# A change to a kernel

A Trainium2 kernel in raw Bass. Each change is traced through the code before it is run; then its result is given, and at the end why.

## The inputs

From the reference program:

~~~python
D_MODEL = 1024
BATCH = 1
SEQ = 1024
DEPTH = 2
N_ATTN_HEADS = 4
QK_NOPE_DIM = 128
QK_ROPE_DIM = 64
QK_HEAD_DIM = QK_NOPE_DIM + QK_ROPE_DIM
V_HEAD_DIM = 128
Q_RANK = 256
KV_RANK = 128
ATTN_WIDTH = N_ATTN_HEADS * V_HEAD_DIM
ROPE_THETA = 10000.0
Q_BLOCK = 128
CONV_CH = 512
CONV_WIDTH = 31
CONV_PAD = CONV_WIDTH // 2
D_MIX = ATTN_WIDTH + CONV_CH
IN_WIDTH = Q_RANK + KV_RANK + QK_ROPE_DIM + 2 * CONV_CH
N_EXPERTS = 16
CAPACITY_FACTOR = 2
EXPERT_FF = 1024
N_MOD = 6
EPS = 1e-6
DEPTH_2 = 1
HG_HEADS = 4
HG_KDIM = 128
HG_VDIM = 128
HG_WIDTH = HG_HEADS * HG_KDIM
CHUNK = 32
LRU_WIDTH = 512
LRU_BLOCKS = 8
LRU_BLOCK_DIM = LRU_WIDTH // LRU_BLOCKS
CONV_WIDTH_2 = 4
LRU_C = 8.0
D_MIX_2 = HG_WIDTH + LRU_WIDTH
D_IN = 4 * HG_WIDTH + 2 * LRU_WIDTH
D_FF = -(-8 * D_MODEL // (3 * 256)) * 256
_drawn_inputs = setup_inputs
def setup_inputs(seed=0):
    out = dict(first_inputs(seed))
    for name, value in second_inputs(seed + 1).items():
        if name != "x":
            out[name + "_2"] = value
    return out
def setup_inputs(seed=0):
    import zlib
    import numpy as np
    out = dict(_drawn_inputs(seed))
    spreads = {}
    factors = {'norm1_g': 4.03,
     'b_ada': 3.274,
     'q_latent_g': 8.0,
     'kv_latent_g': 4.405,
     'q_head_g': 8.0,
     'k_head_g': 8.0,
     'conv_b': 6.992,
     'conv_norm_g': 3.014,
     'conv_norm_b': 8.0,
     'norm2_g': 2.926,
     'mix_norm_w_2': 3.621,
     'hg_norm_w_2': 24.519,
     'lru_ba_2': 47.559,
     'lru_bx_2': 29.464,
     'ffn_norm_w_2': 13.245,
     'final_norm_w_2': 7.475,
     'conv_b_2': 4.688}
    for name, (base, spread) in spreads.items():
        noise = np.random.default_rng([zlib.crc32(name.encode()), seed]).standard_normal(out[name].shape)
        drawn = base * np.exp(spread * noise) if base else spread * noise
        out[name] = __import__('jax').numpy.asarray(drawn.astype(out[name].dtype))
    for name, factor in factors.items():
        out[name] = (out[name] * factor).astype(out[name].dtype)
    return out
~~~

## The kernel

This version passes the check below. Parts that the changes do not touch are left out, as marked.

~~~python
from contextlib import ExitStack, contextmanager
import numpy as np
import concourse.bass as bass
from concourse import mybir
F32 = mybir.dt.float32
F32R = mybir.dt.float32r
I32 = mybir.dt.int32
U32 = mybir.dt.uint32
ALU = mybir.AluOpType
ACT = mybir.ActivationFunctionType
AX = mybir.AxisListType
P = 128
S = 1024
D = 1024
DT = D // P
TB = S // P
HALF = 512
EPS = 1e-6
DEPTH = 2
# ... lines 20 to 38 left out
EXPERTS = 16
CAP = 2 * S // EXPERTS
# ... lines 41 to 46 left out
N_MOD = 6
# ... lines 48 to 51 left out
NEXT_RING = 4
# ... lines 53 to 80 left out
for _name, _n in (("ident", P), ("ones", P), ("turn", P), ("causal", P),
                  ("inv_freq", 1), ("sel", 11 * 2 * HEADS), ("flip", P)):
# ... lines 83 to 92 left out
    def wait(self, n=None):
        self.eng.wait_ge(self.sem, self.base + (self.n if n is None else n))
    def step(self, ins):
        self.inc(ins)
        self.wait()
# ... lines 98 to 107 stand in the diff
        @contextmanager
        def own_semaphores():
            before, home = set(sem_names), sem_home[0]
            with ExitStack() as mine:
                sem_home[0] = mine
                yield
                with nc.Block() as block:
# ... lines 115 to 121 stand in the diff
                        for at in range(1, len(own) + 1):
                            if at == len(own) or own[at] != own[at - 1] + 1:
                                pool.sem_clear(range(own[first], own[at - 1] + 1))
                                first = at
            sem_home[0] = home
        psum = top.enter_context(nc.psum_tensor("psum", [P, 8, HALF], F32))
        def bank(i):
            return psum[:, i, :]
        def banks(i):
            return psum[:, i:i + 2, :].rearrange("p a b -> p (a b)")
# ... lines 132 to 134 left out
        const = sb("const", [P, CC["flip"][0]])
# ... lines 136 to 139 left out
        first_only = top.enter_context(ExitStack())
# ... lines 141 to 143 left out
        flip = sb("flip", [P, P], F32, first_only)
        mod = sb("mod", [P, 2, DT], F32, first_only)
        b_ada = sb("b_ada", [P, DEPTH, N_MOD, DT], F32, first_only)
# ... lines 147 to 150 left out
        ident, ones, turn = cc("ident"), cc("ones"), cc("turn")
        ones_col = const[:, CC["ones"][0]:CC["ones"][0] + 1]
        def block_of(t):
            return slice(t * P, (t + 1) * P) if isinstance(t, int) else bass.ds(t * P, P)
# ... lines 155 to 162 left out
        def load_first(sp, tiles, n):
            return sp.dma_start(first_w[:].rearrange("p b k m -> p b (k m)"), tiles[bass.ds(n, 2)].rearrange("b p n -> p b n"))
        def setup():
            with ExitStack() as ctx:
# ... lines 167 to 171 left out
                mod_rows = sb("ada_rows", [P, HALF], F32, ctx)
# ... lines 173 to 182 left out
                cols_bank = 1
                def mod_row(c, half):
                    row = 32 * (2 * c + half)
                    return psum[row:row + 1, 6 - 2 * c + half, :]
                with nc.Block() as block:
                    @block.sync
                    def _(sp):
# ... lines 190 to 194 left out
                        sp.dma_start(const[:], A["consts"][:, 0:CC["flip"][0]]).then_inc(small_in, 16)
# ... lines 196 to 199 left out
                        sp.dma_start(flip[:], A["consts"][:, CC["flip"][0]:N_CONST]).then_inc(more_in, 16)
                        sp.dma_start(b_ada[:].rearrange("p l n j -> p (l n j)"), A["b_ada_cols"]).then_inc(more_in, 16)
# ... lines 202 to 206 left out
                    def _(pool):
                        pool.memset(mod_rows[:], 0.0).then_inc(zeroed, 1)
                        pool.memset(zero_row[:], 0.0).then_inc(zeroed, 1)
                    @block.tensor
                    def _(pe):
                        pe.wait_ge(c_ready, 1)
                        for at, (c, n) in enumerate(order):
# ... lines 214 to 220 left out
                            if at == 3:
                                pe.wait_ge(sq_added, DT - 1)
                                column_sums(pe, psum[:, 0, 0:TB], (sq_sum[:],)).then_inc(summed, 1)
# ... lines 224 to 227 left out
                        for j in range(DT // 2):
                            mm = pe.transpose(psum[:, cols_bank, j * P:(j + 1) * P], mod_rows[:, j * P:(j + 1) * P], ident)
                        mm.then_inc(turned, 1)
                    @block.scalar
                    def _(act):
# ... lines 233 to 242 left out
                        act.activation(root[:], psum[:, 0, 0:TB], ACT.Sqrt, bias=EPS, scale=1.0 / D).then_inc(rooted, 1)
# ... lines 244 to 246 left out
                        for c in (1, 0):
                            act.wait_ge(multiplied, 2 - c)
                            act.copy(mod_rows[64 * c:64 * c + 1, :], mod_row(c, 0)).then_inc(rows_taken, 1)
                    @block.vector
                    def _(dve):
# ... lines 252 to 279 left out
                        for c in (1, 0):
                            dve.wait_ge(multiplied, 2 - c)
                            dve.tensor_copy(mod_rows[64 * c + 32:64 * c + 33, :], mod_row(c, 1)).then_inc(rows_taken, 1)
                        dve.wait_ge(more_in, 48)
                        dve.wait_ge(turned, 1)
                        dve.tensor_tensor(mod[:].rearrange("p c (h j) -> p (c h) j", h=2), turned_rows(cols_bank),
                                          b_ada[:, 0, 0:2, :].rearrange("p c (h j) -> p (c h) j", h=2), ALU.add).then_inc(added, 1)
        def half_of(n):
            return slice(n * HALF, (n + 1) * HALF)
        def turned_rows(n):
            return bank(n).rearrange("p (j g z) -> p g j z", g=4, z=32)[:, :, :, 0]
# ... lines 291 to 296 left out
        def spread_columns(pe, out, cols):
            for b in range(TB):
                mm = pe.transpose(out[:, b * P:(b + 1) * P], cols[:, b:b + 1].to_broadcast([P, P]), ident)
# ... lines 300 to 328 left out
        def stream_tiles(sp, tiles, w, pairs, between=None):
# ... lines 330 to 334 left out
            with sp.Fori(2, pairs) as i:
# ... lines 336 to 358 left out
        def split_lo_tiles(pool, w, pairs):
            with pool.Fori(1, pairs) as i:
# ... lines 361 to 365 left out
        def split_tiles(pool, w, pairs):
            for b in range(2):
                pool.sem_inc(w["split"][b], 1)
            with pool.Fori(1, pairs) as i:
# ... lines 370 to 383 left out
        def linear(pe, x_hi, x_lo, K, w, pairs, inputs, between=None, after=()):
# ... lines 385 to 401 left out
            def run(first, end):
                with pe.Fori(first, end) as i:
# ... lines 404 to 416 left out
        def tile_of(t):
            return lambda n: t[bass.ds(n, 1)].rearrange("a p (k m) -> p (a k) m", m=P)
        def layer(l):
            with ExitStack() as ctx:
# ... lines 421 to 427 left out
                with ExitStack() as mixing:
                    mixing.enter_context(own_semaphores())
                    mix = sb("mix", [P, DT, S], F32, mixing)
                    with ExitStack() as before:
                        y = sb("y", [P, CT, YW], F32, before)
                        latents = before.enter_context(ExitStack())
# ... lines 434 to 465 left out
        def project(l, lcols, modl, gain, lc, shift, lat, y, mix, q):
            with ExitStack() as ctx:
# ... lines 468 to 479 left out
                lat_sums = psum[:, 6, 0:2 * TB]
                conv_pairs, kv_pair, q_pair, pairs = (0, 1, 4, 5), 2, 3, IN_TILES // 2
                with nc.Block() as block:
                    @block.sync
                    def _(sp):
# ... lines 485 to 488 left out
                        for name, at in (("w_uq", q["w_uq"]), ("w_uk", q["w_k"])):
                            sp.dma_start(at, A[name][bass.ds(l, 1)].rearrange("a p n -> p (a n)")).then_inc(next_in, 16)
# ... lines 491 to 545 left out
                    def _(dve):
                        dve.sem_inc(read[1], 1)
                        dve.tensor_copy(modl[:, 0:2, :], mod[:]).then_inc(gains, 1)
# ... lines 549 to 634 left out
        def heads(l, lc, lat, q, y, mix):
# ... lines 636 to 639 left out
            with ExitStack() as ctx:
# ... lines 641 to 667 left out
                with nc.Block() as block:
                    @block.sync
                    def _(sp):
                        sp.dma_start(w_v, A["w_uv"][bass.ds(l, 1)].rearrange("a p n -> p (a n)")).then_inc(w_in, 16)
                        with sp.Fori(0, TB) as i:
                            sp.dma_start(moe_rows[bass.ds(i * P, P), :], zero_row[:]).then_inc(zeroed, 16)
# ... lines 674 to 693 left out
                    def _(act):
# ... lines 695 to 722 left out
                        act.wait_ge(back, 1)
# ... lines 724 to 802 left out
                    def _(pe):
# ... lines 804 to 869 left out
                        mm.then_inc(back, 1)
# ... lines 871 to 897 left out
        def attend(l, lc, y, mix, q):
            q_nope, q_rope, v = q["q_nope"], q["q_rope"], q["v"]
            k_hi, k_lo, k_parts = q["k_hi"], q["k_lo"], q["k_parts"]
            with ExitStack() as ctx:
# ... lines 902 to 927 left out
                with nc.Block() as block:
                    @block.sync
                    def _(sp):
                        sp.dma_start(first_out_tile(), tile_of(A["w_out"])(l * DT)).then_inc(next_in, 16)
                        with sp.Fori(0, last_blk) as blk:
                            nxt = blk + 1
                            for pair in range(HEADS // 2):
                                sp.wait_ge(staged[pair], 4 * blk + 4)
                                load_rope(sp, q, pair, bass.ds(nxt * P, P), rope_loaded)
# ... lines 937 to 940 left out
                    def _(pool):
# ... lines 942 to 956 left out
                        with pool.Fori(0, last_blk) as blk:
                            nxt = blk + 1
                            pool.wait_ge(conv_step, n_conv * blk + 1)
                            pool.tensor_copy(taps[:], lc("conv_w")[:, bass.ds(n_conv * blk + first_tap, n_conv)]).then_inc(taps_in, 1)
                            for pair in range(HEADS // 2):
                                pool.wait_ge(scores_done, HEADS * blk + 2 * pair + 2)
                                stage(pair, blk + 2, bass.ds(nxt * P, P))
                    @block.tensor
                    def _(pe):
# ... lines 966 to 978 left out
                        def turn_probs(slot, g, first_bank=4):
                            pe.wait_ge(probs_done, g + 1)
                            for b in range(2):
                                if first_bank == 4:
                                    pe.wait_ge(copied[b], g + 1)
                                for t in range(TB // 2):
                                    k = b * (TB // 2) + t
                                    mm = pe.transpose(psum[:, first_bank + b, t * P:(t + 1) * P], probs[:, slot, k * P:(k + 1) * P], ident)
                                mm.then_inc(turned[b], 1)
                        def outputs(h, slot, g, blk):
                            pe.wait_ge(out_copied[slot], 2 * blk + h // 2 + 1)
                            for k in range(TB):
                                if k % (TB // 2) == 0:
                                    pe.wait_ge(copied[k // (TB // 2)], g + 2)
                                mm = pe.matmul(psum[:, 6 + slot, 0:P], v[:, k, h * VD:(h + 1) * VD], probs_t[:, slot, k, :],
                                               start=k == 0, stop=k == TB - 1)
                            mm.then_inc(pv_done[slot], 1)
                        with pe.Fori(0, last_blk) as blk:
# ... lines 997 to 1015 left out
                    def _(act):
# ... lines 1017 to 1025 left out
                        def copies(h, slot, g, blk, first_bank=4):
                            act.wait_ge(pv_done[slot], 2 * blk + h // 2 + 1)
                            for b in range(2):
                                act.wait_ge(turned[b], g + 1)
                                act.copy(probs_t[:, slot, b * (TB // 2):(b + 1) * (TB // 2), :],
                                         psum[:, first_bank + b, :].rearrange("p (t m) -> p t m", m=P)).then_inc(copied[b], 1)
                        def output(h, slot, blk):
                            act.wait_ge(pv_done[slot], 2 * blk + h // 2 + 2)
                            act.copy(mix[:, h, block_of(blk)], psum[:, 6 + slot, 0:P]).then_inc(out_copied[slot], 1)
                        with act.Fori(0, last_blk) as blk:
                            for h in range(HEADS):
                                g = HEADS * blk + h
                                copies(h, h % 2, g, blk)
                                exps((h + 2) % HEADS, h % 2, g + 2, bass.ds(blk if h < 2 else blk + 1, 1))
# ... lines 1040 to 1050 left out
                    def _(dve):
# ... lines 1052 to 1063 left out
                        def conv_tap(blk, t):
# ... lines 1065 to 1070 left out
                            else:
                                src, tap = y[:, CT - 1, bass.ds(n_conv * blk + t, S)], taps[:, t:t + 1]
# ... lines 1073 to 1083 left out
                        with dve.Fori(0, last_blk) as blk:
                            dve.wait_ge(taps_in, blk + 1)
                            dve.wait_ge(conv_step, n_conv * blk + 1)
                            for h in range(HEADS):
# ... lines 1088 to 1091 left out
                                maxima((h + 2) % HEADS, slot, g + 2, bass.ds(blk if h < 2 else blk + 1, 1))
# ... lines 1093 to 1108 left out
        def conv_norm_and_mix(l, lc, mix, gate, modl):
            with ExitStack() as ctx:
# ... lines 1111 to 1130 left out
                mod_psum = psum[:, 7, 0:LATE_CHUNKS * DT]
                ada_in = [sem(f"lo_ada_in{i}") for i in range(LATE_RING)]
                ada_used, reduced, mods_done = sem("lo_ada_used"), sem("lo_reduced"), sem("lo_mods_done")
# ... lines 1134 to 1138 left out
                with nc.Block() as block:
                    @block.sync
                    def _(sp):
# ... lines 1142 to 1145 left out
                        def load_ada(first, end):
                            for q in range(first, end):
                                if q >= LATE_RING:
                                    sp.wait_ge(ada_used, q - LATE_RING + 1)
                                else:
                                    sp.wait_ge(lo_done, q + 1)
                                chunk, k = divmod(q, DT)
                                row = (l * N_MOD + 2 + chunk) * DT + k
                                sp.dma_start(mix[:, q % LATE_RING, :], A["w_ada"][bass.ds(row, 1)].rearrange("a p m -> p (a m)")).then_inc(
                                    ada_in[q % LATE_RING], 16)
                        for n in range(1, LO_BUFS):
                            load_tile(n)
                        load_ada(0, LATE_RING)
                        for n in range(LO_BUFS, 2 * LO_BUFS):
                            load_tile(n)
                        load_ada(LATE_RING, LATE_RING + before_add)
                        load_tile(2 * LO_BUFS)
                        load_ada(LATE_RING + before_add, LATE_RING + ends[1])
                        load_tile(2 * LO_BUFS + 1)
                        load_ada(LATE_RING + ends[1], n_steps)
                    @block.tensor
                    def _(pe):
                        def reduce_mod(c):
                            pe.wait_ge(ada_used, (c + 1) * DT)
# ... lines 1170 to 1208 left out
                    def _(dve):
# ... lines 1210 to 1222 left out
                        def mod_steps(first, end):
                            for q in range(first, end):
                                chunk, k = divmod(q, DT)
                                dve.wait_ge(ada_in[q % LATE_RING], 16 * (q // LATE_RING + 1))
                                if k:
                                    dve.wait_ge(ada_used, q)
                                elif chunk >= 2:
                                    dve.wait_ge(reduced, chunk - 1)
                                mod_product(dve, mod_acc[chunk % 2], mix[:, q % LATE_RING, :], k).then_inc(ada_used, 1)
# ... lines 1232 to 1257 left out
                        dve.tensor_tensor(gate, mod_psum[:, 0:DT], b_ada[:, bass.ds(l, 1), 2, :].rearrange("p l j -> p (l j)"),
# ... lines 1259 to 1281 left out
                        dve.tensor_tensor(modl[:, 3:N_MOD, :], mod_psum[:, DT:4 * DT].rearrange("p (n j) -> p n j", j=DT),
                                          b_ada[:, bass.ds(l, 1), 3:N_MOD, :].rearrange("p l n j -> p (l n) j"), ALU.add).then_inc(mods_done, 1)
# ... lines 1284 to 1327 left out
        def mix_out(tag, tiles, rows, back):
            with ExitStack() as ctx:
# ... lines 1330 to 1334 left out
                with nc.Block() as block:
                    @block.sync
                    def _(sp):
                        def x_back_in():
                            sp.wait_ge(lo_done, DT // 2)
                            back(sp, 0, DT // 2).then_inc(x_back, 16)
                        back(sp, DT // 2, DT).then_inc(x_back, 16)
# ... lines 1342 to 1396 left out
        def experts_part(l, lc, modl, gain, shift, gate):
            with ExitStack() as ctx:
                slots = sb("slots", [P, EXPERTS], U32, ctx)
                slot_gate = sb("slot_gate", [P, EXPERTS], F32, ctx)
                token = sb("slot_token", [P, EXPERTS], F32, ctx)
# ... lines 1402 to 1417 left out
        def route(l, lc, modl, gain, shift, slots, slot_gate, token, pieces):
            load_piece, raw, hi, lo, loaded, w_hi, w_lo = pieces
            with ExitStack() as ctx:
                h = sb("rt_h", [P, DT, S], F32, ctx)
                rows = sb("rt_rows", [P, 2, D], F32, ctx)
# ... lines 1423 to 1429 stand in the diff
                aff = sb("aff", [P, TB, EXPERTS], F32, ctx)
                stat = sb("rt_stat", [P, 3, TB], F32, ctx)
                assert CAP == P and S // 2 == HALF
                halves = sb("rt_halves", [P, TB // 2, 2, EXPERTS], F32, ctx)
                aff_t = sq_sum[0:2 * EXPERTS, 0:HALF]
                best, place, place_f = (sq_sum[0:2 * EXPERTS, HALF + n * CAP:HALF + (n + 1) * CAP] for n in range(3))
                place = place.bitcast(U32)
                chosen = sb("chosen", [P, 2, 2, EXPERTS], F32, ctx)
                pick = sb("rt_pick", [P, 2, EXPERTS], F32, ctx)
                gains = sem("rt_gains")
                names = ("w_in", "scaled", "h_ready", "logits", "logit_copied", "turned", "soft", "exp_done", "aff_done",
                         "aff_turned", "aff_copied", "step", "place_done", "back", "chosen", "flipped", "slots_done")
                (w_in, scaled, h_ready, logits, logit_copied, turned, soft, exp_done, aff_done, aff_turned, aff_copied, step,
                 place_done, back, chosen_done, flipped, slots_done) = [sem("rt_" + n) for n in names]
# ... lines 1444 to 1446 left out
                ada_in = [sem(f"rt_ada_in{i}") for i in range(NEXT_RING)]
                ada_used, row_taken, mod_turned, mod_done = [sem("rt_" + n) for n in (
                    "ada_used", "mod_row_taken", "mod_turned", "mod_done")]
                mod_bank, cols_bank, back_psum = 5, 1, psum[:, 5, 0:4 * EXPERTS]
                flip_psum = psum[:, 4, 0:4 * EXPERTS].rearrange("p (a b e) -> p a b e", a=2, b=2)
                turned_logits = psum[:, 4, 0:HALF // 2].rearrange("p (b x) -> p b x", b=TB // 2)
                soft_psum = psum[:, 4, 0:HALF // 2].rearrange("p (b h z e) -> p h b z e", b=TB // 2, h=2, e=EXPERTS)[:, :, :, 0, :]
# ... lines 1454 to 1458 left out
                with nc.Block() as block:
                    @block.sync
                    def _(sp):
                        sp.dma_start(w_r[:], A["w_router"][bass.ds(l, 1)].rearrange("a (k p) e -> p (a k) e", p=P)).then_inc(w_in, 16)
                        def load_ada(first, end):
                            for q in range(first, end):
                                if q >= NEXT_RING:
                                    sp.wait_ge(ada_used, q - NEXT_RING + 1)
                                row = nxt * N_MOD * DT + q
                                sp.dma_start(ada[q % NEXT_RING][:], A["w_ada"][bass.ds(row, 1)].rearrange("a p m -> p (a m)")).then_inc(
# ... lines 1469 to 1482 stand in the diff
                    def _(act):
                        act.wait_ge(gains, 2)
                        for k in range(DT):
                            act.wait_ge(scaled, k + 1)
                            act.activation(h[:, k, :], h[:, k, :], ACT.Identity, scale=gain[:, 1, k:k + 1],
# ... lines 1488 to 1493 left out
                        act.copy(aff_t, bank(0)[0:2 * EXPERTS, :]).then_inc(aff_copied, 1)
                        for j in range(SPLIT_EARLY):
                            act.wait_ge(loaded[j], 16)
                            act.copy(hi[j][:], raw[j][:]).then_inc(w_hi, 1)
                        for blk in range(TB):
                            b = blk % 2
                            act.wait_ge(row_turned[b], blk // 2 + 1)
# ... lines 1501 to 1508 stand in the diff
                    def _(dve):
                        dve.tensor_scalar(gain[:, 1, :], modl[:, 4, :], 1.0, None, ALU.add).then_inc(gains, 1)
                        dve.wait_ge(gains, 1)
                        dve.tensor_tensor(gain[:, 1, :], gain[:, 1, :], lc("norm2"), ALU.mult).then_inc(gains, 1)
# ... lines 1513 to 1519 left out
                        dve.tensor_tensor(aff_halves, soft_psum, by_half(stat[:, 0, :]).unsqueeze(3).to_broadcast(
                            [P, 2, TB // 2, EXPERTS]), ALU.subtract).then_inc(soft, 1)
# ... lines 1522 to 1526 left out
                        for half in range(2):
                            blocks = slice(half * TB // 2, (half + 1) * TB // 2)
                            dve.tensor_tensor(halves[:, :, half, :], aff[:, blocks, :], stat[:, 2, blocks].unsqueeze(2).to_broadcast(
                                [P, TB // 2, EXPERTS]), ALU.mult).then_inc(aff_done, 1)
                        dve.wait_ge(aff_copied, 1)
                        ch = Chain(dve, step)
                        for r in range(CAP // 8):
                            at = slice(8 * r, 8 * r + 8)
                            ch.step(dve.max(best[:, at], aff_t))
                            ch.step(dve.max_index(place[:, at], best[:, at], aff_t))
                            ch.step(dve.match_replace(aff_t, best[:, at], aff_t, -1.0))
                        dve.tensor_copy(place_f, place).then_inc(place_done, 1)
                        dve.wait_ge(back, 1)
                        dve.tensor_copy(chosen[:].rearrange("p a b e -> p (a b e)"), back_psum).then_inc(chosen_done, 1)
                        dve.wait_ge(flipped, 1)
                        first, take = (pick[:, i, :] for i in range(2))
                        dve.tensor_tensor(slot_gate[:], chosen[:, 1, 0, :], flip_psum[:, 1, 1, :], ALU.max).then_inc(slots_done, 1)
                        ch.step(dve.tensor_tensor(first, chosen[:, 1, 0, :], flip_psum[:, 1, 1, :], ALU.is_ge))
                        ch.step(dve.tensor_scalar(token[:], flip_psum[:, 0, 1, :], float(HALF), None, ALU.add))
                        ch.step(dve.tensor_tensor(take, chosen[:, 0, 0, :], token[:], ALU.subtract))
# ... lines 1547 to 1556 stand in the diff
                            c, k = divmod(q, DT)
                            pe.wait_ge(ada_in[q % NEXT_RING], 16 * (q // NEXT_RING + 1))
                            for half in range(2):
                                mm = pe.matmul(bank(mod_bank)[mod_row(c, half), :], c_act[:, k:k + 1],
                                               ada[q % NEXT_RING][:, half_of(half)], start=k == 0, stop=k == DT - 1)
                            mm.then_inc(ada_used, 1)
# ... lines 1563 to 1565 left out
                            for half in range(2):
                                mm = pe.matmul(bank(half)[logit_rows[half], :], w_r[:, k, :], h[:, k, half_of(half)],
                                               start=k == 0, stop=k == DT - 1)
                        mm.then_inc(logits, 1)
                        pe.wait_ge(logit_copied, 2)
# ... lines 1571 to 1577 stand in the diff
                            mm = pe.transpose(bank(0)[0:2 * EXPERTS, b * P:(b + 1) * P], halves[:, b, :, :].rearrange("p h e -> p (h e)"),
                                              ident)
                        mm.then_inc(aff_turned, 1)
                        for blk in range(TB):
                            b = blk % 2
                            if blk >= 2:
                                pe.wait_ge(row_copied[b], blk // 2)
# ... lines 1585 to 1593 stand in the diff
                        pe.transpose(back_psum[:, 2 * EXPERTS:4 * EXPERTS], best, both).then_inc(back, 1)
# ... lines 1595 to 1603 stand in the diff
                return sp.dma_start(buf[:], one.rearrange("a p (k n) -> p (a k) n", n=HALF))
            return load
        def run_experts(l, slots, slot_gate, token, gate, pieces):
            _, raw, hi, lo, loaded, w_hi, w_lo = pieces
            with ExitStack() as ctx:
# ... lines 1609 to 1624 left out
                last = EXPERTS - 1
# ... lines 1626 to 1642 left out
                with nc.Block() as block:
                    @block.sync
                    def _(sp):
                        sp.wait_ge(gathered, 16)
                        sp.dma_start(lcols[:], A["layer_cols"][bass.ds((l + 1) % DEPTH, 1)].rearrange("a p n -> p (a n)")).then_inc(next_in, 16)
# ... lines 1648 to 1650 left out
                        with sp.Fori(1, last) as e:
# ... lines 1652 to 1660 left out
                        sp.wait_ge(w_lo, PIECES * EXPERTS)
# ... lines 1662 to 1664 left out
                    def _(pool):
                        def gather(e, count):
                            pool.tensor_copy(idx_in[:], slots[:, bass.ds(e, 1)]).then_inc(idx_in_done, 1)
                            pool.wait_ge(idx_in_done, 1)
                            pool.wait_ge(idx_in_done, count)
                            pool.indirect_dma_start(xe[:], None, h2_rows, bass.IndirectOffsetOnAxis(ap=idx_in[:, 0:1], axis=0)).then_inc(gathered, 16)
                        def scatter(e, count, written, left):
                            pool.tensor_copy(idx_out[:], slots[:, bass.ds(e, 1)]).then_inc(idx_out_done, 1)
# ... lines 1673 to 1675 left out
                            pool.indirect_dma_start(moe_rows, bass.IndirectOffsetOnAxis(ap=idx_out[:, 0:1], axis=0), ye[:], None,
# ... lines 1677 to 1684 left out
                        with pool.Fori(0, EXPERTS - 2) as e:
# ... lines 1686 to 1692 left out
                    def _(pe):
                        def turn_rows(e):
                            pe.wait_ge(gathered, 16 * e + 16)
                            for b in range(2):
                                for k in range(4):
                                    mm = pe.transpose(psum[:, turn_bank[b], k * P:(k + 1) * P], xe[:, (4 * b + k) * P:(4 * b + k + 1) * P], ident)
                                mm.then_inc(xe_turned, 1)
                        def turn_hidden(e, f):
                            pe.wait_ge(hid_done, 2 * e + f + 1)
                            for k in range(4):
                                mm = pe.transpose(psum[:, hid_bank[f], k * P:(k + 1) * P], hid[:, f, k * P:(k + 1) * P], ident)
# ... lines 1704 to 1734 left out
                        def sum_rows(n):
                            if n >= len(sum_banks):
                                pe.wait_ge(x_added, n - len(sum_banks) + 1)
                            for t in range(TB):
                                if n == 0 and t % 2 == 0:
                                    pe.wait_ge(sums_in[t // 2], 16)
                                pe.matmul(banks(sum_banks[n % 3])[:, t * P:(t + 1) * P], sums[t // 2][:, t % 2, n * P:(n + 1) * P], ident,
# ... lines 1742 to 1751 left out
                        with pe.Fori(0, last) as e:
# ... lines 1753 to 1775 left out
                    def _(act):
# ... lines 1777 to 1792 left out
                        def output(e):
                            act.wait_ge(w_used, PIECES * e + PIECES)
                            act.wait_ge(ye_free, e + 1)
                            for o in range(2):
                                act.activation(ye[:, o * HALF:(o + 1) * HALF], bank(6 + o), ACT.Copy,
                                               scale=slot_gate[:, bass.ds(e, 1)]).then_inc(ye_done, 1)
# ... lines 1799 to 1818 left out
                        with act.Fori(0, last) as e:
                            expert(e, True)
                        expert(last, False)
                        act.wait_ge(w_used, PIECES * EXPERTS)
# ... lines 1823 to 1837 left out
                    def _(dve):
# ... lines 1839 to 1873 left out
                        with dve.Fori(0, last) as e:
# ... lines 1875 to 1929 left out
        def project2(mix, qfg, xc, lru, v, kd, last, s2):
            q, f, g = (qfg[:, i, :, :] for i in range(3))
            with ExitStack() as ctx:
# ... lines 1933 to 1956 left out
                with nc.Block() as block:
                    @block.sync
                    def _(sp):
                        tiles = tile_of(A["w_in"])
                        stream_tiles(sp, lambda n: tiles(n + DEPTH * IN_TILES), w, n_pairs, lambda: sp.dma_start(
# ... lines 1962 to 2043 left out
                    def _(dve):
# ... lines 2045 to 2092 left out
                        def convolve(j):
# ... lines 2094 to 2099 left out
                            for back in range(LTAPS):
                                n = j * LTAPS + LTAPS - 1 - back
                                tap = cw[:, n:n + 1]
                                if back == 0:
                                    ins = dve.tensor_scalar(xc[:, j, :], raw_x, tap, cb[:, j:j + 1], ALU.mult, ALU.add)
                                else:
                                    dve.wait_ge(conv, LTAPS * j + back)
                                    ins = dve.scalar_tensor_tensor(out=xc[:, j, back:], in0=raw_x[:, 0:S - back], scalar=tap,
# ... lines 2108 to 2174 left out
        def mixers(qfg, v, kd, last, s2):
            q, ks, g = (qfg[:, i, :, :] for i in range(3))
            out = kd
            with ExitStack() as ctx:
# ... lines 2179 to 2200 left out
                def head(i, h):
                    return psum[:, i, h * P:(h + 1) * P]
# ... lines 2203 to 2223 left out
                with nc.Block() as block:
# ... lines 2225 to 2242 left out
                    def _(pe):
                        def scores_of(t):
# ... lines 2245 to 2249 left out
                            for h in range(HG):
                                for part in range(2):
                                    first = part * P // 2
                                    rows, cols = slice(first, first + CHUNK), slice(first + CHUNK, first + 2 * CHUNK)
                                    pe.matmul(psum[rows, b, h * P + cols.start:h * P + cols.stop],
                                              ks[:, h, t * P + rows.start:t * P + rows.stop], q[:, h, t * P + cols.start:t * P + cols.stop],
                                              start=True, stop=True, tile_position=(0, first))
                        def far_scores(t):
                            b = score_banks[t % 2]
                            wait_staged(pe, t, 3)
                            for h in range(HG):
                                mm = pe.matmul(psum[0:P // 2, b, h * P + P // 2:(h + 1) * P], km[:, t % 2, h, :], qm[:, t % 2, h, :],
                                               start=True, stop=True, tile_position=(0, 0))
                            mm.then_inc(scores, 1)
                        def turn_values(t):
                            if t >= 1:
                                pe.wait_ge(v_copied, t)
                            for h in range(HG):
                                mm = pe.transpose(head(v_bank, h), v[:, h, block_of(t)], ident)
                            mm.then_inc(v_turned, 1)
                        def turn_keys(t):
# ... lines 2271 to 2273 left out
                            for h in range(HG):
                                mm = pe.transpose(head(ke_bank, h), ke[:, t % 2, h, :], ident)
# ... lines 2276 to 2408 left out
        def feed_forward(gain):
# ... lines 2410 to 2412 left out
            with ExitStack() as ctx:
# ... lines 2414 to 2430 left out
                with nc.Block() as block:
                    @block.sync
                    def _(sp):
# ... lines 2434 to 2439 left out
                        def load_down(g):
                            sp.wait_ge(wd_split, 2 * g + 1)
                            sp.dma_start(wd_raw[:], A["w_down_2"][bass.ds(g * G * P, G * P), :].rearrange(
                                "(k p) n -> p k n", p=P)).then_inc(wd_loaded, 16)
                        load_up(0, range(1, G))
                        with sp.Fori(0, groups - 1) as g:
# ... lines 2446 to 2449 left out
                    def _(pool):
# ... lines 2451 to 2466 left out
                        with pool.Fori(0, groups - 1) as g:
# ... lines 2468 to 2479 left out
                    def _(pe):
# ... lines 2481 to 2521 left out
                        with pe.Fori(0, groups - 1) as g:
                            up(g + 1)
                            down(g, lambda part, j: part[:, bass.ds(G * (g % 2) + j, 1), :].rearrange("p a s -> p (a s)"), 2 * g + 3,
# ... lines 2525 to 2536 left out
                    def _(act):
# ... lines 2538 to 2552 left out
                        with act.Fori(0, groups) as g:
                            gates(g, lambda part, j: part[:, bass.ds(G * (g % 2) + j, 1), :].rearrange("p a s -> p (a s)"))
# ... lines 2555 to 2566 left out
                    def _(dve):
# ... lines 2568 to 2604 left out
                        slot = lambda g: lambda part, j: part[:, bass.ds(G * (g % 2) + j, 1), :].rearrange("p a s -> p (a s)")
                        hidden(0, lambda part, j: part[:, j, :])
                        with dve.Fori(0, groups - 1) as g:
# ... lines 2608 to 2615 left out
        def final_norm(out, gain):
            with ExitStack() as ctx:
                res = sb("res", [P, DT, S], F32, ctx)
                scaled, stored = sem("fn_scaled"), sem("fn_stored")
                with nc.Block() as block:
# ... lines 2621 to 2623 left out
                    @block.sync
                    def _(sp):
                        for k in range(DT):
                            sp.wait_ge(scaled, k + 1)
                            sp.dma_start(out[k * P:(k + 1) * P, :], res[:, k, :]).then_inc(stored, 16)
# ... lines 2629 to 2636 stand in the diff
def host_arrays(inputs):
    f = {n: np.asarray(a) for n, a in inputs.items()}
    def cols(v, rows=P):
        v = np.asarray(v)
        return np.ascontiguousarray(v.reshape(-1, rows).T)
    def tiles(w):
        k, n = w.shape
        return np.ascontiguousarray(w.reshape(k // P, P, n // P, P).transpose(2, 1, 0, 3).reshape(n // P, P, k))
    def expert_weights(gate, up, down):
        n = gate.shape[0]
# ... lines 2647 to 2652 left out
    for l in range(DEPTH):
# ... lines 2654 to 2686 left out
    consts[:, CC["ident"][0]:CC["ident"][1]] = np.eye(P)
    consts[:, CC["flip"][0]:CC["flip"][1]] = np.eye(P)[::-1]
# ... lines 2689 to 2704 left out
    return {
        "x_t": np.ascontiguousarray(f["x"][0].T), "c_cols": cols(f["c"][0]), "consts": consts,
        "positions": np.ascontiguousarray(f["positions"]), "token_row": np.arange(S, dtype=np.float32).reshape(1, S),
        "b_ada_cols": cols(f["b_ada"]),
        "w_ada": np.ascontiguousarray(f["w_ada"].reshape(DEPTH, DT, P, N_MOD, D).transpose(0, 3, 1, 2, 4).reshape(-1, P, D)),
# ... lines 2710 to 2712 left out
        "w_out": np.concatenate([tiles(f["w_out"][l]) for l in range(DEPTH)]),
# ... lines 2714 to 2719 left out
def kernel(**inputs):
# ... lines 2721 to 2724 left out
    aps = {n: nc.dram_tensor(n + "_dram", a.shape, mybir.dt.from_np(a.dtype), kind="ExternalInput").ap() for n, a in arrays.items()}
# ... lines 2726 to 2729 left out
~~~

## The check

Each version is built for the chip and then run in the instruction-level simulator with its race detector on. The run must end, and the outputs must be finite and agree with the reference within bounds. A version can fail by a data race, a semaphore race, a deadlock, NaN or inf, wrong values, a read of memory that it has not written, or a refusal by the build. The simulator fills memory that was never written with NaN and refuses most reads of bytes that still belong to an earlier tile.

## Change 1, to the kernel above

~~~diff
--- before.py
+++ after.py
@@ -98,10 +98,12 @@
 def build(nc, A):
     sem_names = {}
     with ExitStack() as top:
+        stage_of = [""]
         def sb(name, shape, dt=F32, ctx=top):
-            return ctx.enter_context(nc.sbuf_tensor(name, shape, dt))
+            return ctx.enter_context(nc.sbuf_tensor(stage_of[0] + name, shape, dt))
         sem_home = [top]
         def sem(name):
+            name = stage_of[0] + name
             assert name not in sem_names
             sem_names[name] = sem_home[0].enter_context(nc.semaphore(name))
             return sem_names[name]
@@ -115,7 +117,7 @@
                     @block.gpsimd
                     def _(pool):
                         own = sorted(sem_names[name].num for name in sem_names if name not in before)
-                        for name in ("ex_gathered", "ex_scattered"):
+                        for name in (stage_of[0] + "ex_gathered", stage_of[0] + "ex_scattered"):
                             if name in sem_names and name not in before:
                                 pool.dma_reset(range(sem_names[name].num, sem_names[name].num + 1))
                         first = 0
@@ -1423,7 +1425,8 @@
                 w_r = sb("w_r", [P, DT, EXPERTS], F32, ctx)
                 ada = [sb(f"rt_ada{i}", [P, D], F32, ctx) for i in range(NEXT_RING)]
                 mod_rows = ada[0][:, 0:HALF]
-                nxt = (l + 1) % DEPTH
+                nxt = l + 1
+                n_ada = 2 * DT if nxt < DEPTH else 0
                 logit_rows = [slice(32 * half, 32 * half + EXPERTS) for half in range(2)]
                 both_logits = slice(0, 32 + EXPERTS)
                 logit = sq_sum[:, 0:HALF]
@@ -1469,14 +1472,14 @@
                                     ada_in[q % NEXT_RING], 16)
                         for j in range(SPLIT_EARLY):
                             load_piece(sp, raw[j], 0, j).then_inc(loaded[j], 16)
-                        load_ada(0, NEXT_RING)
+                        load_ada(0, min(NEXT_RING, n_ada))
                         for j in range(SPLIT_EARLY, RAW):
                             load_piece(sp, raw[j], 0, j).then_inc(loaded[j], 16)
-                        load_ada(NEXT_RING, NEXT_RING + 2)
+                        load_ada(NEXT_RING, min(NEXT_RING + 2, n_ada))
                         for t in range(TB):
                             sp.wait_ge(row_copied[t % 2], t // 2 + 1)
                             sp.dma_start(h2_rows[t * P:(t + 1) * P, :], rows[:, t % 2, :]).then_inc(rows_out[t % 2], 16)
-                            load_ada(min(NEXT_RING + 2 + 2 * t, 2 * DT), min(NEXT_RING + 4 + 2 * t, 2 * DT))
+                            load_ada(min(NEXT_RING + 2 + 2 * t, n_ada), min(NEXT_RING + 4 + 2 * t, n_ada))
                         for b in range(2):
                             sp.wait_ge(rows_out[b], 16 * TB // 2)
                     @block.scalar
@@ -1501,8 +1504,9 @@
                             if blk >= 2:
                                 act.wait_ge(rows_out[b], 16 * (blk // 2))
                             act.copy(rows[:, b, :], banks(2 + 4 * b)).then_inc(row_copied[b], 1)
-                        act.wait_ge(ada_used, 2 * DT)
-                        for c in range(2):
+                        if n_ada:
+                            act.wait_ge(ada_used, n_ada)
+                        for c in range(2 if n_ada else 0):
                             for half in range(2):
                                 act.copy(mod_rows[mod_row(c, half), :], bank(mod_bank)[mod_row(c, half), :]).then_inc(row_taken, 1)
                     @block.vector
@@ -1547,10 +1551,11 @@
                         ch.step(dve.tensor_tensor(take, take, first, ALU.mult))
                         ch.step(dve.tensor_tensor(token[:], token[:], take, ALU.add))
                         dve.tensor_copy(slots[:], token[:]).then_inc(slots_done, 1)
-                        dve.wait_ge(mod_turned, 1)
-                        dve.tensor_tensor(mod[:].rearrange("p c (h j) -> p (c h) j", h=2), turned_rows(cols_bank),
-                                          b_ada[:, bass.ds(nxt, 1), 0:2, :].rearrange("p l c (h j) -> p (l c h) j", h=2),
-                                          ALU.add).then_inc(mod_done, 1)
+                        if n_ada:
+                            dve.wait_ge(mod_turned, 1)
+                            dve.tensor_tensor(mod[:].rearrange("p c (h j) -> p (c h) j", h=2), turned_rows(cols_bank),
+                                              b_ada[:, bass.ds(nxt, 1), 0:2, :].rearrange("p l c (h j) -> p (l c h) j", h=2),
+                                              ALU.add).then_inc(mod_done, 1)
                     @block.tensor
                     def _(pe):
                         def mod_row_step(q):
@@ -1571,7 +1576,7 @@
                         for b in range(TB // 2):
                             mm = pe.transpose(turned_logits[:, b, both_logits], logit[both_logits, b * P:(b + 1) * P], ident[both_logits, both_logits])
                         mm.then_inc(turned, 1)
-                        for q in range(2):
+                        for q in range(min(2, n_ada)):
                             mod_row_step(q)
                         pe.wait_ge(aff_done, 2)
                         for b in range(TB // 2):
@@ -1585,9 +1590,10 @@
                             for k in range(DT):
                                 mm = pe.transpose(banks(2 + 4 * b)[:, k * P:(k + 1) * P], h[:, k, blk * P:(blk + 1) * P], ident)
                             mm.then_inc(row_turned[b], 1)
-                            for q in range(2 + 2 * blk, min(4 + 2 * blk, 2 * DT)):
+                            for q in range(2 + 2 * blk, min(4 + 2 * blk, n_ada)):
                                 mod_row_step(q)
-                        pe.wait_ge(row_taken, 4)
+                        if n_ada:
+                            pe.wait_ge(row_taken, 4)
                         pe.wait_ge(place_done, 1)
                         both = ident[0:2 * EXPERTS, 0:2 * EXPERTS]
                         pe.transpose(back_psum[:, 0:2 * EXPERTS], place_f, both)
@@ -1595,9 +1601,10 @@
                         pe.wait_ge(chosen_done, 1)
                         pe.matmul(flip_psum.rearrange("p a b e -> p (a b e)"), flip[:], chosen[:].rearrange("p a b e -> p (a b e)"),
                                   start=True, stop=True).then_inc(flipped, 1)
-                        for j in range(DT // 2):
+                        for j in range(DT // 2 if n_ada else 0):
                             mm = pe.transpose(psum[:, cols_bank, j * P:(j + 1) * P], mod_rows[:, j * P:(j + 1) * P], ident)
-                        mm.then_inc(mod_turned, 1)
+                        if n_ada:
+                            mm.then_inc(mod_turned, 1)
         def expert_pieces(l):
             def load(sp, buf, e, j):
                 one = A["w_experts"][bass.ds((l * EXPERTS + e) * PIECES + j, 1), :, :]
@@ -2629,8 +2636,10 @@
                         sp.wait_ge(stored, 16 * DT)
         with own_semaphores():
             setup()
-        with nc.Fori(0, DEPTH) as l:
+        for l in range(DEPTH):
+            stage_of[0] = f"l{l}_"
             layer(l)
+        stage_of[0] = ""
         first_only.close()
         second(A["out"])
     return sem_names
~~~

### Trace

1. The diff, hunk by hunk.
 - `build`: adds `stage_of`; `sb` and `sem` prefix their names with it.
 - `own_semaphores`: the two names looked up for `dma_reset` take the prefix.
 - `route` head: `nxt = l + 1`, `n_ada = 2 * DT if nxt < DEPTH else 0`.
 - `route` sync: the `load_ada` bounds use `n_ada`; buffers `ada[0..3]`, semaphores `ada_in`, `ada_used`.
 - `route` scalar: the wait on `ada_used` and the four copies bank 5 -> `mod_rows` become conditional; `row_taken`.
 - `route` vector: the wait on `mod_turned`, the add into `mod` and `mod_done` become conditional.
 - `route` tensor: `mod_row_step` loops bounded by `n_ada`; the `row_taken` wait, the transposes into bank 1 and `mod_turned` become conditional.
 - Tail: `nc.Fori(0, DEPTH)` becomes a Python loop with prefixes `l0_`, `l1_`, then `""`.

2. Names. Does the second trace of `layer` trip `assert name not in sem_names`? Trip 0 registers, for example, `l0_rt_w_in`, and trip 1 registers `l1_rt_w_in`. The dictionary is never emptied, but the keys differ. Tensor names get the same prefix through `sb`. `setup` and `second` use the empty prefix, as they did before. No collision follows from the printed code.

3. Semaphore clearing. `before` is the set of names on entry. For layer 1 it contains all `l0_` names, so `own` holds only the `l1_` semaphores made inside that context. Their numbers come from `sem_names[name].num`, and `mine` releases them on exit, after the clear block. Could layer 1 clear a number that belongs to someone else? Only new names are listed, so no.
 The generator resumes at exit while `stage_of[0]` is still `"l0_"` or `"l1_"`, because the reset to `""` comes after the loop. `stage_of[0] + "ex_gathered"` therefore equals the key that `sem("ex_gathered")` stored, and the two SWDGE semaphores still get their `dma_reset`. Had the literal stayed unprefixed, the reset would have been lost; the second hunk closes that.

4. Does a reused semaphore number carry a count into layer 1? The clear is in its own `nc.Block()` before `mine` closes, and the next user's instructions are in later Blocks. The passing program uses this same arrangement between `setup` and the first layer, two successive pieces of straight code, and the device does not depend on the back edge of a loop. Whatever the outer loop added at its back edge is not the only thing separating layers: layer 0 ends in Blocks, and its last semaphores are cleared in one too.

5. Integer `l`. `A["w_uq"][bass.ds(l, 1)]`, `b_ada[:, bass.ds(l, 1), 2, :]` and `A["w_ada"][bass.ds(row, 1)]` now get plain integers. Is an integer start used already? In `project2` the tile function takes `n + DEPTH * IN_TILES`, but whether its first `n` are integers lies in left-out lines. The clearer case is in `attend` and `route`: `stage(pair, blk + 2, bass.ds(nxt * P, P))` is dynamic, whereas `load_piece(sp, raw[j], 0, j)` depends on `l`, so neither settles it. A fixed start with count 1 names one in-range row and keeps the dimension that the rearranges `"a p n -> p (a n)"` and `"p l j -> p (l j)"` need.
 Range: `w_ada` has `DEPTH * N_MOD * DT` = 96 rows. Late rows at `l = 1` reach at most (6 + 2 + 3) * 8 + 7 = 95. `lcols` at `l = 1` loads index (1 + 1) % 2 = 0. `w_experts` starts at `l * EXPERTS * PIECES`. All are in range.

6. `route`, `l = 0`. `nxt = 1`, `n_ada = 16`. SP loads q = 0..3, then 4, 5, then pairs 6,7 at t = 0, 8,9 at t = 1, up to 14,15 at t = 4, and empty ranges from t = 5. Row = 1 * 48 + q, 48..63, as `(0 + 1) % 2` gave before. PE runs q = 0, 1, then 2,3 at blk 0 to 14,15 at blk 6, and nothing at blk 7: 16 increments of `ada_used`. ACT waits for 16. This is the old program for that trip.

7. `route`, `l = 1`, SP. `n_ada = 0`. `load_ada(0, 0)` is empty; `load_ada(4, min(6, 0))` is `range(4, 0)`, empty; in the t loop both bounds are `min(..., 0)` = 0, empty. `nxt = 2` is never used to index, so row 96, which would be out of bounds, is never formed. The row stores and `rows_out` waits are unchanged.

8. `l = 1`, PE against ACT. `range(min(2, 0))` and `range(2 + 2 * blk, 0)` are empty, so `ada_used` stays 0. ACT's wait on it is gated by `if n_ada`, and its copies run over `range(0)`, so `row_taken` stays 0. PE's `wait_ge(row_taken, 4)` is gated too. `mod_turned` is incremented only under `if n_ada`, and DVE waits on it only under the same test. Every printed wait on a silenced semaphore is removed with its producer. `mod_done` has no printed waiter; if one exists it is in left-out lines.

9. Did the removed `row_taken` wait protect anything else? It ordered ACT's reads of bank 5 before PE writes `back_psum`, also bank 5. At `l = 1` no `mod_row_step` writes bank 5 and no ACT copy reads it. The printed users are then the two PE transposes and the DVE copy behind `back`. The transposes read `place_f` and `best`: `place_done` sits on the last DVE instruction, and earlier ones passed through `ch.step`, so that wait suffices.
 Does PE's wait order ACT's evacuation of rows? Banks 2-3 and 6-7 are not touched by the tail, which writes banks 5 and 4. Bank 4 is read by DVE as `soft_psum` before `aff_done`, for which PE waits (`wait_ge(aff_done, 2)`), and `flip_psum` is written after `chosen_done`. No pair is left open.

10. Bank 1 at `l = 1`. It held half of the logits, started and stopped within their own group; the turning transposes into it are absent. The `mm.then_inc(mod_turned, 1)` is gated, so it cannot attach to the transpose loop's stale `mm`.

11. Unwritten memory. At `l = 1` `ada[0..3]` is never filled. Its readers were `mod_row_step`, which does not run, and the transposes of `mod_rows`, gated off. `mod` keeps layer 1's values, consumed in `project` by `dve.tensor_copy(modl[:, 0:2, :], mod[:])`. After layer 1 `first_only.close()` frees it, so the skipped value likely had no consumer. That it lived in `first_only` suggests, but does not prove, that `second` does not use it.

12. Space. The SBUF tensors of each layer are entered in stacks that close with the layer, and `ada` keeps its size, so the peak does not grow. The semaphores in `own_semaphores` are returned through `mine`. Lines 421 to 427 might create a semaphore outside that context, and it would then be allocated twice; those lines are left out. The inner loops are doubled in number, but not deeper, and the outer `l` register disappears.

13. Data across layers. `h2_rows` and `moe_rows` in DRAM are rewritten in layer 1. SP waits `rows_out` to 16 * 4 for each slot before its Block ends, and the zeroing DMA of `moe_rows` stands in `heads`, Blocks after layer 0's experts. The dynamic order of work is unchanged.

14. Weighing. Nothing printed leaves an unmatched wait, an index past `w_ada`, or a lost reset. The riskiest new access is the `l = 1` PE write to `back_psum` without the `row_taken` wait, closed by the fact that `n_ada = 0` removes every other use of bank 5. Remaining risk: a hidden waiter on `mod_done`, or a builder limit met by the doubled code. The forecast is a pass with the same values, layer 1's useless prefetch omitted.

Verdict before the run: it passes the check (chance of passing: 87 in 100).

### Result

The version passed the check. It also gave the right result on a Trainium2 chip.

## Why change 1 passed

A near version deadlocked:

~~~text
DeadlockException: Deadlock detected!
simulate(): machine quiescent with 13 timeline(s) still parked — deadlock:
  The program has branches, so an instruction said to be still to come may never run.
  Core 0: DVE is stuck at I-8526 (TensorCopy, kernel.py:1544): l1_rt_back (Sem122) is 0 and must be >= 1. Nothing found on this core adds to it under that name.
  Core 0: SP is stuck at I-8658 (EventSemaphore, just before kernel.py:1653): barrier_Pool_Activation_PE_DVE_SP_release (Sem97) is 0 and must be >= 1. PL I-8661 (EventSemaphore, just before kernel.py:1673) would add 4, but comes 1 instruction after I-866
~~~

From that version to this one:

~~~diff
--- before.py
+++ after.py
@@ -1595,13 +1595,14 @@
                         if n_ada:
                             pe.wait_ge(row_taken, 4)
-                            pe.wait_ge(place_done, 1)
-                            both = ident[0:2 * EXPERTS, 0:2 * EXPERTS]
-                            pe.transpose(back_psum[:, 0:2 * EXPERTS], place_f, both)
-                            pe.transpose(back_psum[:, 2 * EXPERTS:4 * EXPERTS], best, both).then_inc(back, 1)
-                            pe.wait_ge(chosen_done, 1)
-                            pe.matmul(flip_psum.rearrange("p a b e -> p (a b e)"), flip[:], chosen[:].rearrange("p a b e -> p (a b e)"),
-                                      start=True, stop=True).then_inc(flipped, 1)
-                            for j in range(DT // 2):
-                                mm = pe.transpose(psum[:, cols_bank, j * P:(j + 1) * P], mod_rows[:, j * P:(j + 1) * P], ident)
+                        pe.wait_ge(place_done, 1)
+                        both = ident[0:2 * EXPERTS, 0:2 * EXPERTS]
+                        pe.transpose(back_psum[:, 0:2 * EXPERTS], place_f, both)
+                        pe.transpose(back_psum[:, 2 * EXPERTS:4 * EXPERTS], best, both).then_inc(back, 1)
+                        pe.wait_ge(chosen_done, 1)
+                        pe.matmul(flip_psum.rearrange("p a b e -> p (a b e)"), flip[:], chosen[:].rearrange("p a b e -> p (a b e)"),
+                                  start=True, stop=True).then_inc(flipped, 1)
+                        for j in range(DT // 2 if n_ada else 0):
+                            mm = pe.transpose(psum[:, cols_bank, j * P:(j + 1) * P], mod_rows[:, j * P:(j + 1) * P], ident)
+                        if n_ada:
                             mm.then_inc(mod_turned, 1)
         def expert_pieces(l):
~~~

At `l = 1`, `n_ada` is 0, so producers of `row_taken` and `mod_turned` vanish with their waits. The easiest break was gating too much in PE's tail. The routing handshake there serves every layer. DVE executes, without any test, `dve.wait_ge(back, 1)` before copying `back_psum` and `dve.wait_ge(flipped, 1)` before forming `slot_gate`.

What keeps this right is that `if n_ada:` guards only `pe.wait_ge(row_taken, 4)`. `pe.wait_ge(place_done, 1)`, the transpose ending in `.then_inc(back, 1)`, the `chosen_done` wait and the matmul ending in `.then_inc(flipped, 1)` stay outside it. The transposes of `mod_rows` and `mm.then_inc(mod_turned, 1)` have their own tests.

The near version kept all of these lines inside the one `if n_ada:`. Its message shows DVE stuck at I-8526, a TensorCopy, with `l1_rt_back` at 0 and nothing found that adds to it. The prefix `l1_` fits: layer 0 has `n_ada` = 16 and emits the handshake, while layer 1 has 0 and does not. SP parked on the barrier release is likely a consequence. The deciding rule, from the code and confirmed by the message: in every layer where a wait on that layer's semaphore is emitted, increments enough to reach its value must be emitted too.

The trace in hindsight. The forecast was right. Step 8 decided it by pairing each silenced semaphore with its removed waits; step 9 then had the `back` transposes running at `l = 1`. `back` and `flipped` were never paired that way, and step 14 ranked bank 5 reuse as riskiest instead. Step 4 is false on one point: it calls `setup` and the first layer of the passing program two pieces of straight code, but that layer was the first trip of `nc.Fori(0, DEPTH)`. Its conclusion, that no count is carried over, agrees with the pass. Steps 4 and 12 rest partly on what is not printed: what the old outer loop did at its back edge, and whether a semaphore is made outside `own_semaphores`. Step 14's "removes every other use of bank 5" holds only for printed lines. The pass settles the doubts over a hidden `mod_done` waiter, integer `bass.ds` starts and builder limits for the doubled code.

To carry over. When a stage becomes optional per layer through a build-time test, list each increment and each wait in the guarded lines, and check that both ends fall under the same test. Work that every layer needs, here the `place_done`, `back`, `chosen_done`, `flipped` handshake, must stay outside it.
